# A change to a kernel

A Trainium2 kernel in Tile. Each change is traced through the code before it is run; then its result is given, and at the end why.

## The inputs

From the reference program:

~~~python
D_MODEL = 1024
BATCH = 1
SEQ = 256
DEPTH = 1
D_RNN = 1024
RNN_BLOCKS = 8
RNN_BW = D_RNN // RNN_BLOCKS
CONV_W = 4
LRU_C = 8.0
N_HEADS = 8
HEAD_DIM = 128
D_ATTN = N_HEADS * HEAD_DIM
MOBA_BLOCK = 256
MOBA_TOPK = 3
Q_CHUNK = 32
N_BRANCH = 2
D_FF = 2816
FFN_CONV_W = 3
D_IN = 2 * D_RNN + 3 * D_ATTN + N_BRANCH * D_MODEL
EPS = 1e-6
NEG = -1e30
kernel_name = "hybrid_rglru_moba_convffn_block"
_drawn_inputs = setup_inputs
def setup_inputs(seed: int = 0) -> dict:
    key = jax.random.key(seed)
    ks = jax.random.split(key, 24)
    f32 = jnp.float32
    L = DEPTH
    def nrm(k, shape, scale):
        return jax.random.normal(k, shape, f32) * scale
    a0 = jax.random.uniform(ks[9], (L, D_RNN), f32, 0.9, 0.999)
    s0 = a0 ** (1.0 / LRU_C)
    lru_lambda = jnp.log(s0) - jnp.log1p(-s0)
    return {
        "x": jax.random.normal(ks[0], (BATCH, SEQ, D_MODEL), f32),
        "norm1_g": 1.0 + nrm(ks[1], (L, D_MODEL), 0.02),
        "w_in": nrm(ks[2], (L, D_MODEL, D_IN), D_MODEL ** -0.5),
        "conv_w": nrm(ks[3], (L, CONV_W, D_RNN), CONV_W ** -0.5),
        "conv_b": nrm(ks[4], (L, D_RNN), 0.01),
        "w_r": nrm(ks[5], (L, RNN_BLOCKS, RNN_BW, RNN_BW), RNN_BW ** -0.5),
        "b_r": nrm(ks[6], (L, RNN_BLOCKS, RNN_BW), 0.01),
        "w_i": nrm(ks[7], (L, RNN_BLOCKS, RNN_BW, RNN_BW), RNN_BW ** -0.5),
        "b_i": nrm(ks[8], (L, RNN_BLOCKS, RNN_BW), 0.01),
        "lru_lambda": lru_lambda,
        "q_norm_g": 1.0 + nrm(ks[10], (L, HEAD_DIM), 0.02),
        "k_norm_g": 1.0 + nrm(ks[11], (L, HEAD_DIM), 0.02),
        "w_proj_rnn": nrm(ks[12], (L, D_RNN, D_MODEL), D_RNN ** -0.5),
        "w_proj_attn": nrm(ks[13], (L, D_ATTN, D_MODEL), D_ATTN ** -0.5),
        "w_out": nrm(ks[14], (L, D_MODEL, D_MODEL), D_MODEL ** -0.5),
        "norm2_g": 1.0 + nrm(ks[15], (L, D_MODEL), 0.02),
        "w_up": nrm(ks[16], (L, D_MODEL, D_FF), D_MODEL ** -0.5),
        "w_gate": nrm(ks[17], (L, D_MODEL, D_FF), D_MODEL ** -0.5),
        "ffn_conv_w": nrm(ks[18], (L, FFN_CONV_W, D_FF), FFN_CONV_W ** -0.5),
        "ffn_conv_b": nrm(ks[19], (L, D_FF), 0.01),
        "w_down": nrm(ks[20], (L, D_FF, D_MODEL), D_FF ** -0.5),
    }
def setup_inputs(seed=0):
    import zlib
    import numpy as np
    out = dict(_drawn_inputs(seed))
    spreads = {}
    factors = {'norm1_g': 7.048,
     'conv_b': 3.859,
     'b_r': 47.921,
     'b_i': 42.222,
     'q_norm_g': 8.0,
     'k_norm_g': 8.0,
     'norm2_g': 15.332,
     'ffn_conv_b': 43.837}
    for name, (base, spread) in spreads.items():
        noise = np.random.default_rng([zlib.crc32(name.encode()), seed]).standard_normal(out[name].shape)
        drawn = base * np.exp(spread * noise) if base else spread * noise
        out[name] = __import__('jax').numpy.asarray(drawn.astype(out[name].dtype))
    for name, factor in factors.items():
        out[name] = (out[name] * factor).astype(out[name].dtype)
    return out
~~~

## The kernel

This version passes the check below.

~~~python
from contextlib import ExitStack, nullcontext
import concourse.bass as bass
import concourse.tile as tile
from concourse import mybir
from concourse._compat import with_exitstack
from concourse.masks import make_identity
F32 = mybir.dt.float32
F32R = mybir.dt.float32r
I32 = mybir.dt.int32
AF = mybir.ActivationFunctionType
OP = mybir.AluOpType
AX = mybir.AxisListType
P = 128
S = 256
D = 1024
KT = D // P
DFF = 2816
NF = DFF // 256
H = 8
EPS = 1e-6
NEG = -1e30
LRU_C = 8.0
V_CW, V_CB, V_BR, V_BI, V_LAM, V_QG, V_KG, V_G1, V_FW, V_FB, V_G2 = 0, 32, 40, 48, 56, 64, 65, 66, 74, 140, 162
V_N = 170
HALVES, SMALLS, WARM, RAWS = 22, 10, 8, 3
AHEAD_S, AHEAD_L = 2, 3
DVE_HI = (39, 42, 43)
KEPT = {"ups": 1, "upd": 2, "gts": 1, "gtd": 2, "u": 1, "c": 2, "ah": 3, "al": 3}
UNITS = ("rx0 rx1 rx2 rx3 rg0 rg1 rg2 rg3 k0 k1 k2 k3 ri0 q0 q1 ri1 q2 q3 v0 v1 v2 v3 ga0 ga1 ga2 ga3 gb0 "
         "gb1 gb2 gb3 pr0 pr1 pr2 pr3 pa0 pa1 pa2 pa3")
AFTER = {
    "rx0.0": "stats s4",
    "rg0.2": "bcast evac1",
    "rg1.1": "s5 evac0",
    "rg1.2": "conv0 conv1",
    "rg2.0": "evac2",
    "rg2.1": "decay",
    "rg2.2": "s6",
    "rg2.3": "s7",
    "rg3.0": "split0",
    "rg3.1": "s8",
    "rg3.2": "evac3",
    "k0.0": "s9",
    "k0.1": "conv2",
    "k0.2": "conv3",
    "k1.0": "s10",
    "k1.2": "s11",
    "k2.1": "s12",
    "k2.2": "split1 s13",
    "k3.2": "gelu1",
    "k3.3": "s14",
    "ri0.1": "s15",
    "q0.1": "la0 s16 lb0",
    "q1.1": "s17",
    "q1.2": "krs",
    "q2.2": "s18 la1",
    "q2.3": "s19 lc0",
    "q3.0": "Tq0",
    "q3.1": "ks0",
    "q3.2": "gelu0",
    "q3.3": "lb1",
    "v0.1": "qrs",
    "v0.3": "s20 Tk0",
    "v1.2": "ld0",
    "v1.3": "s21",
    "v2.1": "S0 s22",
    "v2.3": "ks1",
    "v3.2": "s23 Tk1",
    "v3.3": "lc1 S1 S2",
    "ga0.0": "P0",
    "ga0.2": "s24",
    "ga1.0": "S3",
    "ga1.1": "s25",
    "ga1.2": "P1 Tq1",
    "ga1.3": "s26",
    "ga2.0": "P2",
    "ga2.1": "O0",
    "ga2.3": "s27",
    "ga3.0": "P3",
    "ga3.1": "S5",
    "ga3.2": "O1 S6",
    "ga3.3": "O3",
    "gb0.0": "O2 S4",
    "gb0.2": "S7 s28",
    "gb1.0": "ld1",
    "gb1.3": "s29 P4",
    "gb2.0": "ya1 s30",
    "gb2.1": "P6 s31 O4",
    "gb2.2": "s32",
    "gb2.3": "P5 P7",
    "gb3.1": "sb0 ya0 ys0",
    "gb3.3": "ys1",
    "pr0.0": "s33",
    "pr0.2": "sa0",
    "pr0.3": "O7",
    "pr1.2": "s34",
    "pr2.0": "sa1",
    "pr3.2": "O5",
    "pr3.3": "sb1",
    "pa0.0": "s35 O6 s36",
    "pa0.3": "s37",
    "pa1.0": "s38",
    "pa2.1": "s39",
    "pa2.2": "m0",
    "pa3.3": "m1",
    "wo.0": "s40",
    "wo.6": "m2",
    "wo.7": "s41 m3",
    "wo.11": "n10 s42",
    "wo.12": "n00",
    "wo.13": "s43",
    "up00.0": "n01 s44",
    "up00.1": "n11 s45",
    "up00.3": "bcast2",
    "up01.0": "s46",
    "gt01.1": "s47",
    "gt01.3": "ur0",
    "up10.2": "s48 s49",
    "up11.2": "gr0",
    "gt10.1": "s50",
    "gt10.2": "fu0 ur1",
    "gt11.1": "s51 fg0",
    "up20.1": "s52",
    "up20.2": "fu1",
    "up21.0": "gr1",
    "up21.1": "s53",
    "gt20.1": "s54",
    "gt21.0": "ur2 fg1 s55",
    "dn0.1": "s56",
    "dn0.2": "gr2",
    "dn1.1": "s57",
    "up30.1": "s58",
    "up30.2": "fu2",
    "up31.3": "s59",
    "gt30.1": "fg2 s60 s61",
    "gt31.1": "s62",
    "dn2.0": "ur3",
    "dn2.2": "gr3",
    "dn2.3": "fu3",
    "dn3.1": "s63",
    "up40.1": "s64 s65",
    "gt40.1": "fg3 s66",
    "gt40.2": "ur4",
    "gt41.0": "fu4",
    "gt41.2": "s67",
    "dn4.2": "gr4",
    "dn4.3": "s68",
    "dn5.0": "s69",
    "dn6.1": "s70",
    "dn6.2": "fg4",
    "dn7.3": "s71",
    "last.1": "s72",
    "last.2": "s73",
    "dn9.3": "s74",
}
@with_exitstack
def trunk_layer(ctx: ExitStack, tc: tile.TileContext, xT, x, vec, win_fm, win_tm, wri, wpr, wpa,
                wout, wup, wgate, wdown, out):
    nc = tc.nc
    PSUM = bass.MemoryType.PSUM
    const = ctx.enter_context(tc.tile_pool(name="const", bufs=1))
    wp = ctx.enter_context(tc.tile_pool(name="wp", bufs=RAWS))
    halfp = ctx.enter_context(tc.tile_pool(name="halfp", bufs=HALVES))
    work = ctx.enter_context(tc.tile_pool(name="work", bufs=2))
    dram = ctx.enter_context(tc.tile_pool(name="dram", bufs=4, space=bass.MemoryType.DRAM))
    psA = ctx.enter_context(tc.tile_pool(name="psA", bufs=4, space=PSUM))
    psB = ctx.enter_context(tc.tile_pool(name="psB", bufs=4, space=PSUM))
    def half(name, dt=F32):
        return halfp.tile([P, 1024], dt, tag="half", name=name)
    def small(name, n, dt=F32):
        return work.tile([P, 512], dt, tag="small", name=name, bufs=SMALLS)[:, :n]
    def f(ap):
        return ap.bitcast(F32)
    def kt(t):
        return t.rearrange("p (k t) -> p k t", t=S)
    class Act:
        def __init__(self, name, dt=F32):
            self.name, self.dt, self.h = name, dt, {}
        def half(self, i):
            if i not in self.h:
                self.h[i] = half(f"{self.name}{i}", self.dt)
            return self.h[i]
        def __getitem__(self, k):
            return kt(self.half(k // 4))[:, k % 4, :]
        def pair(self, c):
            return kt(self.half(c // 2))[:, 2 * (c % 2):2 * (c % 2) + 2, :]
    class Column:
        def __init__(self, pieces, i):
            self.pieces, self.i = pieces, i
        def __getitem__(self, at):
            k, c = divmod(at[1].start, 256)
            return self.pieces[k // 2, self.i // 2][:, self.i % 2, k % 2, c:c + at[1].stop - at[1].start]
    stream = []
    def add(src):
        stream.append(src)
        return len(stream) - 1
    def two(w, base, c):
        g, kh = c // 2, c % 2
        return w[base + 2 * g:base + 2 * g + 2, :, kh * 1024:(kh + 1) * 1024].rearrange("c p n -> p c n")
    source = {"rx": lambda c: win_fm[c], "rg": lambda c: win_fm[4 + c], "ri": lambda c: wri[c],
              "q": lambda c: win_tm[c], "k": lambda c: win_tm[4 + c], "v": lambda c: win_tm[8 + c],
              "ga": lambda c: two(win_fm, 8, c), "gb": lambda c: two(win_fm, 12, c),
              "pr": lambda c: two(wpr, 0, c), "pa": lambda c: two(wpa, 0, c)}
    units = [(u[:-1], int(u[-1])) for u in UNITS.split()]
    chunk = {u: add(source[u[0]](u[1])) for u in units}
    c_wo = [add(wout[c]) for c in range(4)]
    NP = NF // 2
    c_up, c_gt, c_dn = {}, {}, []
    for p in range(NP):
        for c, kh in ((c_up, 0), (c_gt, 0), (c_up, 1), (c_gt, 1)) if p == 0 else (
                (c_up, 0), (c_up, 1), (c_gt, 0), (c_gt, 1)):
            c[p, kh] = add(two(wup if c is c_up else wgate, 0, 2 * p + kh))
        if p >= 2:
            c_dn += [add(wdown[j]) for j in (2 * p - 4, 2 * p - 3)]
    c_dn += [add(wdown[j]) for j in range(2 * NP - 4, 2 * NP - 2)]
    c_up[NP], c_gt[NP] = add(wup[NF - 1]), add(wgate[NF - 1])
    c_dn += [add(wdown[j]) for j in range(NF - 3, NF)]
    last = len(stream) - 1
    raw, hi, lo = {}, {}, {}
    ptr = {"load": 0, "split": 0}
    def load_next(pieces=1):
        i = ptr["load"]
        ptr["load"] += 1
        raw[i] = wp.tile([P, 2048], F32, tag="raw", name=f"raw{i}")
        if len(stream[i].shape) == 3:
            nc.sync.dma_start(raw[i].rearrange("p (c n) -> p c n", c=2), stream[i])
            return
        n = stream[i].shape[-1] // pieces
        for a in range(pieces):
            s = slice(a * n, (a + 1) * n)
            nc.sync.dma_start(raw[i][:, s], stream[i][:, s])
    def split_tiles():
        i = ptr["split"]
        ptr["split"] += 1
        hi[i] = wp.tile([P, 2048], F32R, tag="hi", name=f"hi{i}", bufs=4)
        lo[i] = wp.tile([P, 2048], F32R, tag="lo", name=f"lo{i}", bufs=3)
        return i
    def split_part(i, s, on_dve=False):
        (nc.vector.tensor_copy if on_dve else nc.scalar.copy)(hi[i][:, s], raw[i][:, s])
        nc.vector.tensor_sub(lo[i][:, s], raw[i][:, s], f(hi[i][:, s]))
    def advance(i):
        while ptr["split"] <= min(i, last):
            while ptr["load"] <= min(ptr["split"] + AHEAD_L, last):
                load_next()
            j = split_tiles()
            n, m = min(2048, stream[j].shape[-1] * (2 if len(stream[j].shape) == 3 else 1)), {4: 2}.get(j, 1)
            for a in range(m):
                split_part(j, slice(a * n // m, (a + 1) * n // m), j in DVE_HI)
    def split2(dh, dl, src):
        nc.scalar.copy(dh, src)
        nc.vector.tensor_sub(dl, src, f(dh))
    def mm3(o, ah, al, bh, bl, start, stop, skip=False):
        nc.tensor.matmul(o, ah, bh, start=start, stop=False, skip_group_check=skip)
        nc.tensor.matmul(o, ah, bl, start=False, stop=False, skip_group_check=skip)
        nc.tensor.matmul(o, al, bh, start=False, stop=stop, skip_group_check=skip)
    def fm_mm(ps, i, ah, al, ks=range(KT), shared=False, js=range(2)):
        for j in js:
            for k in ks:
                cs = slice(k * 256 + j * P, k * 256 + (j + 1) * P)
                mm3(ps[:, j, :], hi[i][:, cs], lo[i][:, cs], ah[k], al[k],
                    k == 0 and not (shared and j), k == KT - 1, shared)
    def bank(name):
        return psB.tile([P, 512], F32, tag="B", name=name)
    def fm_ps(name):
        return kt(bank(name))
    xTs = Act("xT")
    g1 = const.tile([P, KT], F32, name="g1")
    nc.scalar.dma_start(g1, vec[:, V_G1:V_G1 + KT])
    ones = const.tile([P, P], F32, name="ones")
    nc.vector.memset(ones, 1.0)
    warm = bank("warm")
    for n in range(WARM):
        nc.tensor.matmul(warm[:, :P], ones, ones, start=True, stop=True)
    START = 4
    def pieces(name, dt=F32):
        p = {}
        for a in range(2):
            t = wp.tile([P, 2048], dt, tag=name, name=f"{name}s{a}", bufs={"raw": RAWS, "hi": 4, "lo": 3}[name])
            for c in range(2):
                p[a, c], p[a + 2, c] = t[:, c * 1024:(c + 1) * 1024], half(f"{name}s{a + 2}{c}", dt)
        return {k: v.rearrange("p (c k n) -> p c k n", c=2, k=2) for k, v in p.items()}
    sraw, shi, slo = pieces("raw"), pieces("hi", F32R), pieces("lo", F32R)
    for i in range(START):
        hi[i], lo[i] = Column(shi, i), Column(slo, i)
    ptr["load"] = ptr["split"] = START
    xs = const.tile([P, 2, D], F32, name="xs")
    def load_x(a, b):
        nc.sync.dma_start(kt(xTs.half(a // 4))[:, a % 4:a % 4 + b - a, :], xT[:, a:b, :])
    def load_w(a, c, js=slice(0, 2), ks=slice(0, 2)):
        src = win_fm[2 * c + js.start:2 * c + js.stop, :, (2 * a + ks.start) * 256:(2 * a + ks.stop) * 256]
        nc.sync.dma_start(sraw[a, c][:, js, ks], src.rearrange("c p (k n) -> p c k n", n=256))
    one, two_, both = slice(0, 1), slice(1, 2), slice(0, 2)
    load_x(0, 1)
    load_w(0, 0, one, one)
    nc.scalar.preload_act_table(AF.Exp)
    load_w(0, 0, two_, one)
    load_w(0, 1, both, one)
    load_x(1, 2)
    for c in range(2):
        load_w(0, c, both, two_)
    for a in range(1, 4):
        load_x(2 * a, 2 * a + 2)
        for c in range(2):
            load_w(a, c)
    pv = const.tile([P, V_N], F32, name="pv")
    nc.sync.dma_start(pv, vec)
    for t in range(2):
        nc.sync.dma_start(xs[:, t, :], x[t * P:(t + 1) * P, :])
    load_next(2)
    ident = const.tile([P, P], F32, name="ident")
    make_identity(nc, ident)
    mask = const.tile([P, 3 * P], F32, name="mask")
    nc.gpsimd.memset(mask, 0.0)
    for b in (0, 2):
        nc.gpsimd.affine_select(mask[:, b * P:(b + 1) * P], mask[:, b * P:(b + 1) * P], pattern=[[-1, P]],
                                compare_op=OP.is_ge, fill=NEG, base=0, channel_multiplier=1)
    def rsqrt(v, dst, scale, n):
        t = work.tile([P, 3, 2 * H], F32, tag="rsq", name="rsq")[:, :, :n]
        x_, y, z = t[:, 0, :], t[:, 1, :], t[:, 2, :]
        nc.vector.tensor_scalar(x_, v, scale, EPS, op0=OP.mult, op1=OP.add)
        nc.vector.tensor_scalar(y.bitcast(I32), x_.bitcast(I32), 1, None, op0=OP.logical_shift_right)
        nc.vector.tensor_scalar(y.bitcast(I32), y.bitcast(I32), -1, 0x5F3759DF, op0=OP.mult, op1=OP.add)
        for n_it in range(3):
            nc.vector.tensor_mul(z, y, y)
            nc.vector.scalar_tensor_tensor(z, z, -0.5, x_, op0=OP.mult, op1=OP.mult)
            nc.vector.scalar_tensor_tensor(dst if n_it == 2 else y, z, 1.5, y, op0=OP.add, op1=OP.mult)
    xgh, xgl = Act("xgh", F32R), Act("xgl", F32R)
    with tc.manual_schedule(engines={mybir.EngineType.Activation, mybir.EngineType.DVE}):
        start_end = [None, None]
        def split_x(k):
            g = g1[:, k:k + 1]
            nc.scalar.activation(xgh[k], xTs[k], AF.Copy, scale=g)
            return lambda: nc.vector.scalar_tensor_tensor(xgl[k], xTs[k], g, f(xgh[k]), op0=OP.mult, op1=OP.subtract)
        def split_w(a, c, js=slice(0, 2), ks=slice(0, 2), e=nc.scalar.copy):
            r, h, l = sraw[a, c][:, js, ks], shi[a, c][:, js, ks], slo[a, c][:, js, ks]
            start_end[0] = e(h, r).ins
            return lambda: start_end.__setitem__(1, nc.vector.tensor_sub(l, r, f(h)).ins)
        x = split_x(0)
        w = split_w(0, 0, one, one, nc.vector.tensor_copy)
        x()
        w()
        split_w(0, 0, two_, one)()
        split_w(0, 1, both, one)()
        split_x(1)()
        for c in range(2):
            split_w(0, c, both, two_)()
        for a in range(1, 4):
            for k in (2 * a, 2 * a + 1):
                split_x(k)()
            for c in range(2):
                split_w(a, c)()
    rbc = const.tile([P, S], F32, name="rbc")
    rs1 = const.tile([P, 2], F32, name="rs1")
    dg = const.tile([P, 2, P], F32, name="dg")
    def norm1_stats():
        ss = const.tile([P, 2], F32, name="ss1")
        sq = half("sq1")
        for t in range(2):
            nc.scalar.activation(sq, xs[:, t, :], AF.Square, accum_out=ss[:, t:t + 1])
        rsqrt(ss, rs1, 1.0 / D, 2)
        for t in range(2):
            nc.vector.tensor_scalar(dg[:, t, :], ident, rs1[:, t:t + 1], None, op0=OP.mult)
    def norm1_bcast():
        ps = bank("rbcp")
        for t in range(2):
            nc.tensor.matmul(ps[:, t * P:(t + 1) * P], ones, dg[:, t, :], start=True, stop=True)
        nc.scalar.copy(rbc, ps[:, :S])
    cdec = const.tile([P, KT], F32, name="cdec")
    def make_decay():
        lam = pv[:, V_LAM:V_LAM + KT]
        w = const.tile([P, 6, KT], F32, name="decw")
        with tc.issue_after(conv_done[-1]):
            nc.vector.tensor_scalar(w[:, 5, :], lam, -1.0, 0.0, op0=OP.mult, op1=OP.max)
            nc.vector.scalar_tensor_tensor(w[:, 0, :], w[:, 5, :], 2.0, lam, op0=OP.mult, op1=OP.add)
        nc.scalar.activation(w[:, 1, :], w[:, 0, :], AF.Exp, scale=-1.0)
        nc.vector.tensor_scalar(w[:, 2, :], w[:, 1, :], 2.0, None, op0=OP.add)
        nc.vector.reciprocal(w[:, 2, :], w[:, 2, :])
        nc.vector.tensor_mul(w[:, 2, :], w[:, 2, :], w[:, 1, :])
        nc.vector.tensor_mul(w[:, 3, :], w[:, 2, :], w[:, 2, :])
        nc.vector.tensor_scalar(w[:, 4, :], w[:, 3, :], 1.0 / 19, None, op0=OP.mult)
        for n in (17, 15, 13, 11, 9, 7, 5, 3):
            nc.vector.scalar_tensor_tensor(w[:, 4, :], w[:, 4, :], 1.0 / n, w[:, 3, :], op0=OP.add, op1=OP.mult)
        nc.vector.scalar_tensor_tensor(w[:, 4, :], w[:, 4, :], 1.0, w[:, 2, :], op0=OP.add, op1=OP.mult)
        nc.vector.scalar_tensor_tensor(w[:, 5, :], w[:, 4, :], 2.0, w[:, 5, :], op0=OP.mult, op1=OP.add)
        nc.vector.tensor_scalar(cdec, w[:, 5, :], -LRU_C, None, op0=OP.mult)
    xr, xa = Act("xr"), Act("xa")
    xah, xal = Act("xah", F32R), Act("xal", F32R)
    conv_done = []
    def rx_evac(c, ps):
        nc.vector.tensor_mul(xr.pair(c), ps, rbc[:, None, :].to_broadcast([P, 2, S]))
    def rx_conv(c):
        for m in (2 * c, 2 * c + 1):
            w = lambda k: pv[:, V_CW + 4 * m + k:V_CW + 4 * m + k + 1]
            nc.scalar.activation(xa[m], xr[m], AF.Identity, scale=w(3), bias=pv[:, V_CB + m:V_CB + m + 1])
            for k in (2, 1, 0):
                d = 3 - k
                done = nc.vector.scalar_tensor_tensor(xa[m][:, d:], xr[m][:, :S - d], w(k), xa[m][:, d:],
                                                      op0=OP.mult, op1=OP.add)
        conv_done.append(done.ins)
    rt, it, tt = Act("rt"), Act("it"), Act("tt")
    def ri_split(h):
        split2(xah.half(h), xal.half(h), xa.half(h))
    def ri(h, i, n4):
        wh = hi[i][:, :1024].rearrange("p (g n d) -> p g n d", g=2, n=4)
        wl = lo[i][:, :1024].rearrange("p (g n d) -> p g n d", g=2, n=4)
        n = 4 * h + n4
        ps = fm_ps(f"ri{n}")
        for g in range(2):
            mm3(ps[:, g, :], wh[:, g, n4, :], wl[:, g, n4, :], xah[n], xal[n], True, True)
        for g, dst, v in ((0, rt, V_BR), (1, it, V_BI)):
            nc.scalar.activation(dst[n], ps[:, g, :], AF.Sigmoid, bias=pv[:, v + n:v + n + 1])
    def lru_a(h):
        r = kt(rt.half(h))
        nc.vector.tensor_mul(r, r, cdec[:, 4 * h:4 * h + 4, None].to_broadcast([P, 4, S]))
        nc.scalar.activation(tt.half(h), rt.half(h), AF.Tanh, scale=-1.0)
    def lru_b(h):
        a, s, t, i = rt.half(h), half(f"a2{h}"), tt.half(h), it.half(h)
        nc.scalar.activation(a, a, AF.Exp)
        nc.scalar.activation(s, a, AF.Square)
        nc.vector.tensor_mul(i, i, xa.half(h))
        nc.vector.scalar_tensor_tensor(t, s, 1.0, t, op0=OP.add, op1=OP.mult)
    def lru_c(h):
        t, i = tt.half(h), it.half(h)
        nc.scalar.activation(t, t, AF.Sqrt)
        nc.vector.tensor_mul(i, i, t)
    def lru_d(h):
        for n in range(4 * h, 4 * h + 4):
            nc.vector.tensor_tensor_scan(out=it[n], data0=rt[n], data1=it[n], initial=0.0,
                                         op0=OP.mult, op1=OP.add)
    qTh, qTl, kTh, kTl = Act("qTh", F32R), Act("qTl", F32R), Act("kTh", F32R), Act("kTl", F32R)
    vh, vl = {}, {}
    ybh, ybl = Act("ybh", F32R), Act("ybl", F32R)
    def tm_mm(ps, i, k, k4, ah, al, split=False):
        at = (lambda a: a.rearrange("p (c k n) -> p k c n", c=2, k=4)[:, k4]) if split else (
            lambda a: a[:, k4 * 512:(k4 + 1) * 512])
        for t in range(2):
            ts = slice(t * P, (t + 1) * P)
            o = ps[t].rearrange("p (c n) -> p c n", c=2) if split else ps[t]
            mm3(o, ah[k][:, ts], al[k][:, ts], at(hi[i]), at(lo[i]), k == 0, k == KT - 1)
    SC = P ** -0.5
    qg, kg = pv[:, V_QG:V_QG + 1], pv[:, V_KG:V_KG + 1]
    rq = const.tile([P, 2, 2, H], F32, name="rq")
    blk = lambda a: a.rearrange("p (b e) -> p b e", e=P)
    raws = {}
    ssq = {n: const.tile([P, 2, 2, H], F32, name=f"ss{n}") for n in "qk"}
    def qk_evac(n, g, ps):
        r = raws[n, g] = half(f"{n}r{g}").rearrange("p (t c) -> p t c", t=2)
        for t in range(2):
            sq = small(f"sq{n}{g}{t}", 512)
            nc.scalar.activation(sq, ps[t], AF.Square, scale=rs1[:, t:t + 1])
            nc.scalar.copy(r[:, t, :], ps[t])
            nc.vector.reduce_sum(ssq[n][:, 0, t, 4 * g:4 * g + 4], blk(sq), axis=AX.X)
    def qk_rs(n):
        v = lambda i: ssq[n][:, i].rearrange("p t h -> p (t h)")
        rsqrt(v(0), v(1), 1.0 / P, 2 * H)
        for t in range(2):
            r = rs1[:, t:t + 1]
            if n == "k":
                nc.vector.tensor_scalar(ssq[n][:, 1, t, :], ssq[n][:, 1, t, :], r, None, op0=OP.mult)
            else:
                for i, sc in ((0, SC), (1, -SC)):
                    nc.vector.tensor_scalar(rq[:, i, t, :], ssq[n][:, 1, t, :], r, sc, op0=OP.mult, op1=OP.mult)
    def k_scale(g):
        r = raws["k", g]
        for t in range(2):
            nc.vector.tensor_mul(blk(r[:, t, :]), blk(r[:, t, :]),
                                 ssq["k"][:, 1, t, 4 * g:4 * g + 4, None].to_broadcast([P, 4, P]))
    def qk_t(n, g):
        dh, dl, gain = {"q": (qTh, qTl, qg), "k": (kTh, kTl, kg)}[n]
        for hp in range(2):
            ps = fm_ps(f"T{n}{g}{hp}")
            for h2 in range(2):
                for t in range(2):
                    hc = slice((2 * hp + h2) * P, (2 * hp + h2 + 1) * P)
                    nc.tensor.transpose(ps[:, h2, t * P:(t + 1) * P], raws[n, g][:, t, hc], ident)
            c = 2 * g + hp
            nc.scalar.activation(dh.pair(c), ps, AF.Copy, scale=gain)
            nc.vector.scalar_tensor_tensor(dl.pair(c), ps, gain, f(dh.pair(c)), op0=OP.mult, op1=OP.subtract)
    def v_evac(g, ps):
        vh[g] = half(f"vh{g}", F32R).rearrange("p (t c) -> p t c", t=2)
        vl[g] = half(f"vl{g}", F32R).rearrange("p (t c) -> p t c", t=2)
        for t in range(2):
            r = rs1[:, t:t + 1]
            nc.scalar.activation(vh[g][:, t, :], ps[t], AF.Copy, scale=r)
            nc.vector.scalar_tensor_tensor(vl[g][:, t, :], ps[t], r, f(vh[g][:, t, :]),
                                           op0=OP.mult, op1=OP.subtract)
    heads = {}
    def att_s(h):
        ps = bank(f"s{h}")
        src = (ps[:, 0:P], ps[:, P:3 * P])
        for t in range(2):
            ts, ks = slice(t * P, (t + 1) * P), slice(0, (t + 1) * P)
            mm3(src[t], qTh[h][:, ts], qTl[h][:, ts], kTh[h][:, ks], kTl[h][:, ks], True, True)
        sm = small(f"sm{h}", 384)
        mx = work.tile([P, 8], F32, tag="mx", name=f"mx{h}")
        dst = (sm[:, 0:P], sm[:, P:3 * P])
        msk = (mask[:, 0:P], mask[:, P:3 * P])
        for t in range(2):
            nc.vector.tensor_tensor_reduce(out=dst[t], in0=src[t], in1=msk[t],
                                           scale=1.0, scalar=-3.0e38, op0=OP.add, op1=OP.max,
                                           accum_out=mx[:, t:t + 1])
        nc.vector.tensor_mul(mx[:, 2:4], mx[:, 0:2], rq[:, 1, :, h])
        for t in range(2):
            nc.scalar.activation(dst[t], dst[t], AF.Exp, bias=mx[:, 2 + t:3 + t], scale=rq[:, 0, t, h:h + 1],
                                 accum_out=mx[:, 4 + t:5 + t])
        nc.vector.reciprocal(mx[:, 6:8], mx[:, 4:6])
        for t in range(2):
            nc.vector.tensor_scalar(dst[t], dst[t], mx[:, 6 + t:7 + t], None, op0=OP.mult)
        heads[h] = sm
    def att_t(h):
        sm = heads[h]
        ps = bank(f"pt{h}")
        for b in range(3):
            nc.tensor.transpose(ps[:, b * P:(b + 1) * P], sm[:, b * P:(b + 1) * P], ident)
        pth, ptl = small(f"pth{h}", 384, F32R), small(f"ptl{h}", 384, F32R)
        split2(pth, ptl, ps[:, :3 * P])
        heads[h] = pth, ptl
    def att_o(h):
        pth, ptl = heads[h]
        ps = bank(f"o{h}")
        va, vb = vh[h // 4], vl[h // 4]
        hs = slice((h % 4) * P, (h % 4 + 1) * P)
        for t, (q, c) in enumerate(((slice(0, S), slice(0, S)), (slice(P, S), slice(S, S + P)))):
            mm3(ps[:, q], va[:, t, hs], vb[:, t, hs], pth[:, c], ptl[:, c], t == 0, t == 1, True)
        split2(ybh[h], ybl[h], ps[:, :S])
    gr, sga, sgb = Act("gr"), Act("sga"), Act("sgb")
    yah, yal = Act("yah", F32R), Act("yal", F32R)
    mh, ml = Act("mh", F32R), Act("ml", F32R)
    rbc2 = rbc[:, None, :].to_broadcast([P, 2, S])
    open_ps, rx_ps = {}, {}
    def gelu(h):
        nc.scalar.activation(gr.half(h), gr.half(h), AF.Gelu_apprx_tanh)
    def ya_mul(h):
        nc.vector.tensor_mul(gr.half(h), gr.half(h), it.half(h))
    def ya_split(h):
        split2(yah.half(h), yal.half(h), gr.half(h))
    def sig_a(h):
        nc.scalar.activation(sga.half(h), sga.half(h), AF.Sigmoid)
    def sig_b(h):
        nc.scalar.activation(sgb.half(h), sgb.half(h), AF.Sigmoid)
    tok = lambda a, g, t: a.half(g)[:, t * 512:(t + 1) * 512]
    def gate_evac(dst, g, ps):
        for t in range(2):
            nc.scalar.activation(tok(dst, g, t), ps[t], AF.Copy, scale=rs1[:, t:t + 1])
    def pr_evac(g, ps):
        for t in range(2):
            nc.vector.tensor_mul(tok(sga, g, t), ps[t], tok(sga, g, t))
    def pa_evac(g, ps):
        for t in range(2):
            m = tok(sgb, g, t)
            nc.vector.tensor_mul(m, ps[t], m)
            nc.vector.tensor_add(m, m, tok(sga, g, t))
    def m_t(c):
        ps = fm_ps(f"mT{c}")
        for k2 in range(2):
            cs = slice((2 * (c % 2) + k2) * P, (2 * (c % 2) + k2 + 1) * P)
            for t in range(2):
                nc.tensor.transpose(ps[:, k2, t * P:(t + 1) * P], tok(sgb, c // 2, t)[:, cs], ident)
        split2(mh.pair(c), ml.pair(c), ps)
    evac = {"v": v_evac, "pr": pr_evac, "pa": pa_evac, "ga": lambda g, ps: gate_evac(sga, g, ps),
            "gb": lambda g, ps: gate_evac(sgb, g, ps)}
    def run_unit(kind, c):
        i = chunk[kind, c]
        if kind == "rx":
            for n in range(START):
                rx_ps[n] = kt(psA.tile([P, 512], F32, tag="A", name=f"rx{n}"))
            for ks in ((0,), (1,), (2, 3), (4, 5), (6, 7)):
                for n in range(START):
                    fm_mm(rx_ps[n], n, xgh, xgl, ks, True)
            yield
            return
        advance(i)
        if kind == "ri":
            for n4 in range(4):
                ri(c, i, n4)
                yield
        elif kind == "rg":
            ps = fm_ps(f"{kind}{c}")
            for j in range(2):
                for h in range(2):
                    fm_mm(ps, i, xgh, xgl, range(4 * h, 4 * h + 4), js=(j,))
                    if j and h:
                        nc.vector.tensor_mul(gr.pair(c), ps, rbc2)
                    yield
        else:
            g, kh = c // 2, c % 2
            if not kh:
                open_ps[kind] = [bank(f"pa{g}{t}") if kind == "pa" else
                                 psA.tile([P, 512], F32, tag="A", name=f"{kind}{g}{t}") for t in range(2)]
            ps = open_ps[kind]
            for k4 in range(4):
                tm_mm(ps, i, 4 * kh + k4, k4, *{"pr": (yah, yal), "pa": (ybh, ybl)}.get(kind, (xgh, xgl)),
                      kind not in "qkv")
                if kh and k4 == 3:
                    evac[kind](g, ps) if kind in evac else qk_evac(kind, g, ps)
                yield
    item = {"stats": norm1_stats, "bcast": norm1_bcast, "decay": make_decay, "krs": lambda: qk_rs("k"),
            "qrs": lambda: qk_rs("q")}
    for n in range(4):
        item[f"evac{n}"] = lambda n=n: rx_evac(n, rx_ps[n])
        item[f"conv{n}"] = lambda n=n: rx_conv(n)
    for n, fn in (("split", ri_split), ("la", lru_a), ("lb", lru_b), ("lc", lru_c), ("ld", lru_d), ("gelu", gelu),
                  ("ya", ya_mul), ("ys", ya_split), ("sa", sig_a), ("sb", sig_b), ("ks", k_scale)):
        for h in range(2):
            item[f"{n}{h}"] = lambda fn=fn, h=h: fn(h)
    for n in "qk":
        for g in range(2):
            item[f"T{n}{g}"] = lambda n=n, g=g: qk_t(n, g)
    for h in range(H):
        for n, fn in (("S", att_s), ("P", att_t), ("O", att_o)):
            item[f"{n}{h}"] = lambda fn=fn, h=h: fn(h)
    for n in range(4):
        item[f"m{n}"] = lambda n=n: m_t(n)
    def run(name, quarters):
        for q, _ in enumerate(quarters):
            with tc.issue_after(start_end[0]) if name == "rx0" else nullcontext(), \
                    tc.issue_after(start_end[1]) if name == "rx0" else nullcontext():
                for n in AFTER.get(f"{name}.{q}", "").split():
                    advance(int(n[1:])) if n[1:].isdigit() and n[0] == "s" else item[n]()
    yo = {}
    h2h, h2l = Act("h2h", F32R), Act("h2l", F32R)
    halves = (slice(0, 512), slice(512, 1024))
    def rows_mm(ps, i, ah, al, t, cs, first, last):
        wh = hi[i].rearrange("p (k c) -> p k c", k=2)
        wl = lo[i].rearrange("p (k c) -> p k c", k=2)
        ts = slice(t * P, (t + 1) * P)
        for kk in range(2):
            mm3(ps, ah[:, kk, ts], al[:, kk, ts], wh[:, kk, cs], wl[:, kk, cs],
                first and kk == 0, last and kk == 1)
    ss2 = const.tile([P, 2, 2], F32, name="ss2")
    rs2 = const.tile([P, 2], F32, name="rs2")
    def norm2(t, hf):
        cs = halves[hf]
        nc.vector.tensor_add(xs[:, t, cs], yo[t, hf], xs[:, t, cs])
    def norm2_t(t, hf):
        ps = bank(f"h2T{t}{hf}").rearrange("p (k t) -> p k t", k=4)
        ts = slice(t * P, (t + 1) * P)
        for k4 in range(4):
            k = 4 * hf + k4
            nc.tensor.transpose(ps[:, k4, :], xs[:, t, k * P:(k + 1) * P], ident)
        for k4 in range(4):
            k = 4 * hf + k4
            g = pv[:, V_G2 + k:V_G2 + k + 1]
            nc.scalar.activation(h2h[k][:, ts], ps[:, k4, :], AF.Copy, scale=g)
            nc.vector.scalar_tensor_tensor(h2l[k][:, ts], ps[:, k4, :], g, f(h2h[k][:, ts]),
                                           op0=OP.mult, op1=OP.subtract)
        nc.scalar.activation(small(f"sq2{t}{hf}", 512), xs[:, t, halves[hf]], AF.Square,
                             accum_out=ss2[:, hf, t:t + 1])
    def wo(j, t, hf):
        advance(c_wo[j])
        if j == 0:
            yo[t, hf] = psA.tile([P, 512], F32, tag="A", name=f"yo{t}{hf}")
        rows_mm(yo[t, hf], c_wo[j], mh.pair(j), ml.pair(j), t, halves[hf], j == 0, j == 3)
    def out_proj():
        for hf in range(2):
            for j in (0, 1):
                for t in range(2):
                    wo(j, t, hf)
                    yield
        for hf in range(2):
            for t in range(2):
                wo(2, t, hf)
                yield
                wo(3, t, hf)
                norm2(t, hf)
                yield
    for t in range(2):
        for hf in range(2):
            item[f"n{t}{hf}"] = lambda t=t, hf=hf: norm2_t(t, hf)
    for kind, c in units:
        if (kind, c) not in (("rx", 1), ("rx", 2), ("rx", 3)):
            run(f"{kind}{c}", run_unit(kind, c))
    run("wo", out_proj())
    rbf = const.tile([P, S], F32, name="rbf")
    rbf2 = rbf[:, None, :].to_broadcast([P, 2, S])
    def norm2_bcast():
        nc.vector.tensor_add(ss2[:, 0, :], ss2[:, 0, :], ss2[:, 1, :])
        rsqrt(ss2[:, 0, :], rs2, 1.0 / D, 2)
        for t in range(2):
            nc.vector.tensor_scalar(dg[:, t, :], ident, rs2[:, t:t + 1], None, op0=OP.mult)
        ps = psA.tile([P, 512], F32, tag="A", name="rbfp")
        for t in range(2):
            nc.tensor.matmul(ps[:, t * P:(t + 1) * P], ones, dg[:, t, :], start=True, stop=True)
        nc.scalar.copy(rbf, ps[:, :S])
    acc, act, kept = {}, {}, {}
    def keep(name, p, dt=F32):
        n = p % KEPT[name]
        if (name, n) not in kept:
            kept[name, n] = half(f"f{name}{n}", dt)
        return kept[name, n]
    def turn(kind, p, ps):
        src, dst = keep(kind + "s", p), keep(kind + "d", p)
        mid = dram.tile([P, 1024], F32, tag="turn", name=f"{kind}m{p}")
        v = src.rearrange("p (j t c b) -> p t c j b", j=4, t=2, c=4)
        for t in range(2):
            nc.vector.transpose(v[:, t], ps[t].rearrange("p (c j b) -> p c j b", c=4, j=4))
        m = mid.rearrange("(j a) (i f) -> i a j f", j=4, i=4)
        for i in range(4):
            nc.sync.dma_start(m[i], src[32 * i:32 * i + 32, :].rearrange("p (j f) -> p j f", j=4))
        def back():
            nc.sync.dma_start(dst, mid)
        item[f"{kind[0]}r{p}"] = back
        return dst.rearrange("p (i t c b) -> p t c i b", i=4, t=2, c=4)
    tok32 = lambda a, t: a.rearrange("p (c t i b) -> p t c i b", t=2, i=4, b=32)[:, t]
    def conv3(c, u, m):
        w = lambda k: pv[:, V_FW + 3 * m + k:V_FW + 3 * m + k + 1]
        nc.scalar.activation(c, u, AF.Identity, scale=w(2), bias=pv[:, V_FB + m:V_FB + m + 1])
        for k in (1, 0):
            d = 2 - k
            nc.vector.scalar_tensor_tensor(c[:, d:], u[:, :S - d], w(k), c[:, d:], op0=OP.mult, op1=OP.add)
    turned, gated = {}, {}
    def pair_up(p):
        d = turned["up", p]
        u, c = keep("u", p), keep("c", p)
        rb = rbf.rearrange("p (t i b) -> p t i b", t=2, i=4)
        for t in range(2):
            nc.vector.tensor_mul(tok32(u, t), d[:, t], rb[:, t, None].to_broadcast([P, 4, 4, 32]))
        for i in range(4):
            conv3(kt(c)[:, i, :], kt(u)[:, i, :], 4 * p + i)
        nc.scalar.activation(c, c, AF.Gelu_apprx_tanh)
        gated[p] = c
    def pair_gate(p):
        c, d = gated[p], turned["gt", p]
        for t in range(2):
            nc.vector.tensor_mul(tok32(c, t), d[:, t], tok32(c, t))
        ah, al = keep("ah", p, F32R), keep("al", p, F32R)
        split2(ah, al, c)
        for i in range(2):
            act[2 * p + i] = tuple(kt(a[:, i * 512:(i + 1) * 512]) for a in (ah, al))
    def up_post(j, ps):
        uc = half(f"fuc{j}")
        u, c = kt(uc[:, :512]), kt(uc[:, 512:])
        nc.vector.tensor_mul(u, ps, rbf2)
        for i in range(2):
            conv3(c[:, i, :], u[:, i, :], 2 * j + i)
        nc.scalar.activation(c, c, AF.Gelu_apprx_tanh)
        return c
    def gate_post(j, c, ps):
        nc.vector.tensor_mul(c, c, ps)
        a = half(f"fa{j}", F32R)
        act[j] = (kt(a[:, :512]), kt(a[:, 512:]))
        split2(*act[j], c)
    def down(j, t, hf):
        n = NF - 1 - ((t, hf) == (1, 1))
        rows_mm(acc[t, hf], c_dn[j], *act[j], t, halves[hf], j == 0, j == n)
    def add_out(t, cs, ps):
        nc.vector.scalar_tensor_tensor(xs[:, t, cs], ps, rs2[:, t:t + 1], xs[:, t, cs], op0=OP.mult, op1=OP.add)
    for p in range(NP):
        item[f"fu{p}"] = lambda p=p: pair_up(p)
        item[f"fg{p}"] = lambda p=p: pair_gate(p)
    item["n11"] = lambda: norm2_t(1, 1)
    item["bcast2"] = norm2_bcast
    def pair_half(kind, p, kh):
        c = (c_up if kind == "up" else c_gt)[p, kh]
        if not kh:
            open_ps[kind, p] = [bank(f"{kind}{p}{t}") for t in range(2)]
        advance(c)
        for k4 in range(4):
            tm_mm(open_ps[kind, p], c, 4 * kh + k4, k4, h2h, h2l, True)
            if kh and k4 == 3:
                turned[kind, p] = turn(kind, p, open_ps[kind, p])
            yield
    def downs(j):
        advance(c_dn[j])
        for t in range(2):
            for hf in range(2):
                if j == 0:
                    acc[t, hf] = psA.tile([P, 512], F32, tag="A", name=f"acc{t}{hf}")
                down(j, t, hf)
                yield
    def last_block():
        pu, pg = fm_ps("upl"), fm_ps("gtl")
        for ps, i in ((pu, c_up[NP]), (pg, c_gt[NP])):
            advance(i)
            for j in range(2):
                for h in range(2):
                    fm_mm(ps, i, h2h, h2l, range(4 * h, 4 * h + 4), js=(j,))
                    if j and h:
                        if ps is pu:
                            c = up_post(NF - 1, pu)
                        else:
                            gate_post(NF - 1, c, pg)
                    yield
    for p in range(NP):
        for kind, kh in (("up", 0), ("gt", 0), ("up", 1), ("gt", 1)) if p == 0 else (
                ("up", 0), ("up", 1), ("gt", 0), ("gt", 1)):
            run(f"{kind}{p}{kh}", pair_half(kind, p, kh))
        if p >= 2:
            run(f"dn{2 * p - 4}", downs(2 * p - 4))
            run(f"dn{2 * p - 3}", downs(2 * p - 3))
    run(f"dn{2 * NP - 4}", downs(2 * NP - 4))
    run(f"dn{2 * NP - 3}", downs(2 * NP - 3))
    run("last", last_block())
    run(f"dn{NF - 3}", downs(NF - 3))
    run(f"dn{NF - 2}", downs(NF - 2))
    add_out(1, halves[1], acc[1, 1])
    advance(c_dn[NF - 1])
    for t in range(2):
        for hf in range(2):
            final = (t, hf) == (1, 1)
            if not final:
                down(NF - 1, t, hf)
            for q in range(2):
                qs = slice(q * 256, (q + 1) * 256)
                cs = slice(hf * 512 + q * 256, hf * 512 + (q + 1) * 256)
                ps = bank(f"end{q}")[:, :256] if final else acc[t, hf][:, qs]
                if final:
                    rows_mm(ps, c_dn[NF - 1], *act[NF - 1], t, cs, True, True)
                add_out(t, cs, ps)
                nc.sync.dma_start(out[t * P:(t + 1) * P, cs], xs[:, t, cs])
def _lay(i):
    import numpy as np
    c = lambda a: np.ascontiguousarray(np.asarray(a))
    def fm(w):
        k, n = w.shape
        return c(w.reshape(k // P, P, n // 256, 256).transpose(2, 1, 0, 3)).reshape(n // 256, P, -1)
    def rows(w):
        k, n = w.shape
        return c(w.reshape(k // 256, 2, P, n).transpose(0, 2, 1, 3)).reshape(k // 256, P, -1)
    def col(v):
        return np.asarray(v).reshape(-1, P).T
    x = np.asarray(i["x"])[0]
    w_in = np.asarray(i["w_in"])[0]
    qkv = w_in[:, 2048:5120]
    tm = c(qkv.reshape(2, 4, P, 6, 512).transpose(3, 0, 2, 1, 4)).reshape(12, P, 2048)
    fmw = fm(np.concatenate([w_in[:, :2048], w_in[:, 5120:]], axis=1))
    wri = np.stack([np.asarray(i["w_r"])[0], np.asarray(i["w_i"])[0]])
    cw = np.asarray(i["conv_w"])[0].reshape(4, 8, P).transpose(2, 1, 0).reshape(P, 32)
    fw = np.asarray(i["ffn_conv_w"])[0].reshape(3, 22, P).transpose(2, 1, 0).reshape(P, 66)
    vec = np.concatenate(
        [cw, col(i["conv_b"][0]), col(np.asarray(i["b_r"])[0].reshape(-1)), col(np.asarray(i["b_i"])[0].reshape(-1)),
         col(i["lru_lambda"][0]), col(i["q_norm_g"][0]), col(i["k_norm_g"][0]), col(i["norm1_g"][0]), fw,
         col(i["ffn_conv_b"][0]), col(i["norm2_g"][0])], axis=1)
    return {
        "xT": c(x.T.reshape(KT, P, S).transpose(1, 0, 2)),
        "x": c(x),
        "vec": c(vec),
        "win_fm": fmw,
        "win_tm": tm,
        "wri": c(wri.reshape(2, 2, 4, P, P).transpose(1, 3, 0, 2, 4)).reshape(2, P, 1024),
        "wpr": fm(np.asarray(i["w_proj_rnn"])[0]),
        "wpa": fm(np.asarray(i["w_proj_attn"])[0]),
        "wout": rows(np.asarray(i["w_out"])[0]),
        "wup": fm(np.asarray(i["w_up"])[0]),
        "wgate": fm(np.asarray(i["w_gate"])[0]),
        "wdown": rows(np.asarray(i["w_down"])[0]),
    }
def kernel(**inputs):
    import numpy as _np
    import concourse.bacc as _bacc
    from concourse.bass_utils import run_bass_kernel_spmd as _run
    nc = _bacc.Bacc("TRN2", target_bir_lowering=False, num_devices=1)
    arrays, args = {}, {}
    for name, a in _lay(inputs).items():
        arrays[f"in_{name}"] = a
        args[name] = nc.dram_tensor(f"in_{name}", a.shape, mybir.dt.from_np(a.dtype), kind="ExternalInput").ap()
    args["out"] = nc.dram_tensor("out_0", (S, D), F32, kind="ExternalOutput").ap()
    with tile.TileContext(nc) as tc:
        trunk_layer(tc, **args)
    r = _run(nc, [arrays], core_ids=[0])
    return _np.asarray(r.results[0]["out_0"]).reshape(1, S, D)
~~~

## The check

Each version is built for the chip and then run in the instruction-level simulator with its race detector on. The run must end, and the outputs must be finite and agree with the reference within bounds. A version can fail by a data race, a semaphore race, a deadlock, NaN or inf, wrong values, a read of memory that it has not written, or a refusal by the build. The simulator fills memory that was never written with NaN and refuses most reads of bytes that still belong to an earlier tile. Tile gives a tile its slot at its first write; tiles of one tag take their slots in the order in which the code first writes them, while other ready work may be reordered; a deadlock over slots is found when the kernel is built. The race detector takes semaphore waits and drains, with what follows from them, as order. Queue order serves between TensorE's matmuls and transposes, except in the row-tile case below; on another engine it does not order a compute instruction's write after an earlier compute instruction's read, whatever the distance. It also counts as data races, when nothing orders them, two engines on one PSUM bank and 32-partition quadrant, reads included; two matmuls from different row tiles of one tiling mode into one bank and quadrant; and two Pool instructions in which different Q7 cores both read or both write the same 16 partitions, the cores being counted from each operand's start partition. A wait on an engine's compute instruction covers its earlier compute instructions. Most reads of SBUF or PSUM bytes last written under another tensor's name are refused, padding included.

## Change 1, to the kernel above

~~~diff
--- before.py
+++ after.py
@@ -30,7 +30,8 @@
          "gb1 gb2 gb3 pr0 pr1 pr2 pr3 pa0 pa1 pa2 pa3")
 AFTER = {
     "rx0.0": "stats s4",
-    "rg0.2": "bcast evac1",
+    "rg0.3": "bcast",
+    "rg1.0": "evac1",
     "rg1.1": "s5 evac0",
     "rg1.2": "conv0 conv1",
     "rg2.0": "evac2",
~~~

### Trace

1. The diff has one hunk, in the `AFTER` table.
 - Line removed: `"rg0.2": "bcast evac1"`.
 - Line added: `"rg0.3": "bcast"`. This moves the call of `norm1_bcast`, which touches a psB bank `rbcp`, tiles `ones` and `dg`, and the const tile `rbc` [128, 256].
 - Line added: `"rg1.0": "evac1"`. This moves `rx_evac(1, rx_ps[1])`, which touches psA bank `rx1`, `rbc`, and `xr.pair(1)`. No shape, tag or semaphore is edited.

2. What does quarter 3 of `rg0` mean in trace order? `run` does `for q, _ in enumerate(quarters)` and calls the items of `f"{name}.{q}"` after the generator has yielded for the q-th time. In `run_unit`, the `rg` branch loops `for j in range(2)`, `for h in range(2)`: first trip (j, h) = (0, 0) yields q=0; (0, 1) yields q=1; (1, 0) yields q=2; (1, 1) yields q=3. Each trip issues `fm_mm` over four k values.

3. Inside the last trip, before its yield, stands `if j and h: nc.vector.tensor_mul(gr.pair(c), ps, rbc2)`. So for c=0 the multiply is traced between the items of `rg0.2` and those of `rg0.3`. Its third operand is `rbc2 = rbc[:, None, :].to_broadcast([P, 2, S])`, all 256 columns of `rbc` on 128 partitions.

4. Who writes `rbc` before that multiply? The tile is made by `rbc = const.tile([P, S], F32, name="rbc")`, which writes nothing. The only write in the kernel is `nc.scalar.copy(rbc, ps[:, :S])` in `norm1_bcast`, and the only call of that function is the item `bcast`. Before the change it ran at `rg0.2`, one trip ahead of the multiply. After it, it runs at `rg0.3`, just behind the multiply.

5. Could some other path run `bcast` earlier, or could scheduling put the copy first? `rx0` has only quarter 0, with `stats s4`, and `rg0.0`, `rg0.1` and `rg0.2` now have no entries. Dependencies are taken in trace order: the multiply is seen first as a reader, and the copy afterwards as a writer that must follow that read. Reordering of ready work cannot turn this into a read after write. Nor has `rbc` an earlier slot holder whose data would do: the const tile has its own name with `bufs=1`, and it receives a slot only at its first write.

6. So the first reader of `rbc` has no producer at all. `rbc` is neither memset nor loaded by DMA. The read is of a tile never written, whatever the schedule.

7. Remaining place: `evac1` at `rg1.0`. `rx_evac(1)` reads `rx_ps[1]`, finished in unit `rx0`, and `rbc`, written at `rg0.3`, so it comes after `bcast`. `conv1` at `rg1.2` reads `xr[2]` and `xr[3]`, written by `xr.pair(1)` at `rg1.0`; `conv0` follows `evac0` at `rg1.1`. That order closes it.

8. PSUM slots: psA keeps `rx0` to `rx3` in four banks; the next psA request is `k0`, after `evac2` at `rg2.0` and `evac3` at `rg3.2`, so the delay of `evac1` holds no later claimant. psB has four banks; `rg0` takes one and `rbcp` the next, first written after the `rg0` matmuls. `warm` is older and has no reader left to wait for. No slot cycle appears.

9. Half tiles: `gr.pair(0)` is first written at the `rg0` multiply, and `xr.half(0)` is now first written at `rg1.0` instead of before it. Their order among the tag's 22 slots changes by one place. Both stay live for a long time in either order, and neither needs the other released.

10. `rg1`, `rg2` and `rg3` read `rbc2` after `bcast`, so only the first pair of `gr` is hit. Had the read been allowed through, its bytes would be the NaN of unwritten memory, and `gelu0` would carry it on into `ya`; the unwritten read itself comes before that.

11. Weighing: one fault, certain on every schedule. The `rg0` multiply consumes `rbc` before its only writer is issued. The forecast is failure by a read of memory never written; NaN in a result or a refusal by the builder are less likely names for the same event.

Verdict before the run: it reads memory that it has not written, or goes out of bounds (chance of passing: 2 in 100).

### Result

The version read memory that it had not written, or went out of bounds.

~~~text
RuntimeError: Attempt to read data for sbuf tensor rbc_191 (id: 37) accessed memory that's uninitialized
~~~

## Trying a fix

Steps 3 and 4 of the trace found this: the message's `rbc_191` is the const tile `rbc`, read by the `rg0` multiply before `bcast` at `rg0.3`. The repair must put that read behind the item, so the multiply moves past the `yield` and both new table places stay.

~~~diff
--- before.py
+++ after.py
@@ -581,7 +581,7 @@
                 for h in range(2):
                     fm_mm(ps, i, xgh, xgl, range(4 * h, 4 * h + 4), js=(j,))
+                    yield
                     if j and h:
                         nc.vector.tensor_mul(gr.pair(c), ps, rbc2)
-                    yield
         else:
             g, kh = c // 2, c % 2
~~~

When `run` resumes the generator after the items of `rg0.3`, `rbc` has its writer, and the multiply depends on it. `evac1` still follows at `rg1.0`. The other units only move the multiply behind their own last items, of which `s7` alone exists and needs neither `gr` nor that bank. `rg0` and `rbcp` take separate psB slots, so no slot wait depends on the delayed read. A changed order of half tiles is the small remaining risk. Chance of passing: 93 in 100.

The patched version passed the check.

The run confirms that the kernel passes with `bcast` at `rg0.3` and `evac1` at `rg1.0`; the patched version was not run on a chip. The patch cures the fault and gives up no table line. The `rg0` multiply still waits for the later `rbc`, holding its psB bank meanwhile. The try says that no slot wait depends on the delayed read, which is too strong: a later psB tile that takes that bank waits for the multiply. No cycle forms, because the multiply waits only for the `rg0` matmuls and for the copy out of `rbcp`, which has a bank of its own. The same multiply could also stand after both loops, without the `if`.

## Why change 1 failed

Tile takes dependencies in the order of the code, so a write traced behind a read becomes a later writer, and the read has no producer. The rule comes from Tile's dependency tracking. Before the change, `bcast` ran at `rg0.2`, ahead of `evac1` in the same entry and of the multiply in the next trip, and that place alone protected these reads. On a chip (not run) the multiply would scale the first `gr` pair by whatever bytes SBUF held, so the harm is real.

The trace in hindsight. The forecast was right, by the real cause. Steps 2 to 4 decided it and hold. The result settles step 5's question, since no scheduling put the copy first. The patched version settles step 7: `evac1` at `rg1.0` does no harm. It also settles the slot doubts of steps 8 and 9 for that version.

Step 9 says "Both stay live for a long time in either order", which is false of `xr.half(0)`: its last readers are `conv0` and `conv1` at `rg1.2`, soon after `evac1` and `evac0` write it. Only the `gr` half lives on, to `gelu0`, `ya0` and `ys0`. The forecast did not rest on that sentence.

To carry over. When an item is moved to a later yield of a generator, check which instructions the generator issues before that yield, and whether any of them reads what the item writes.
